# A change to a kernel

A Trainium2 kernel in Tile for eight cores. Each change is traced through the code before it is run; then its result is given, and at the end why.

## The inputs

From the reference program:

~~~python
D_MODEL = 1024
BATCH = 1
SEQ = 512
DEPTH = 1
D_MIX = D_MODEL
D_ATT = D_MIX // 2
D_HYENA = D_MIX - D_ATT
DIFF_HEAD_DIM = 64
V_HEAD_DIM = 2 * DIFF_HEAD_DIM
N_DIFF_HEADS = D_ATT // V_HEAD_DIM
N_HYENA_GROUPS = 8
HYENA_GROUP_DIM = D_HYENA // N_HYENA_GROUPS
D_IN = 3 * D_ATT + 3 * D_HYENA
HYENA_SHORT_CONV = 3
HYENA_EMB_DIM = 33
HYENA_FILTER_ORDER = 64
HYENA_DECAY_TARGET = 1e-2
HYENA_FAST_DECAY = 0.3
HYENA_SLOW_DECAY = 1.5
D_FF = 2816
REL_BUCKETS = 32
REL_MAX_DIST = 128
Q_BLOCK = 128
RMS_EPS = 1e-6
kernel_name = "hymba_diffattn_hyena_macaron_encoder"
F32 = jnp.float32
_drawn_inputs = setup_float32
def setup_float32(seed: int = 0) -> dict:
    key = jax.random.key(0)
    ks = iter(jax.random.split(key, 48))
    def nrm(shape, scale):
        return jax.random.normal(next(ks), shape, F32) * scale
    def gain(shape):
        return 1.0 + nrm(shape, 0.02)
    D, L, FO, E = D_MODEL, DEPTH, HYENA_FILTER_ORDER, HYENA_EMB_DIM
    return {
        "x": nrm((BATCH, SEQ, D), 1.0),
        "rel_bias": nrm((REL_BUCKETS, N_DIFF_HEADS), 0.2),
        "ffn1_norm": gain((L, D)),
        "ffn1_w_gate": nrm((L, D, D_FF), D ** -0.5),
        "ffn1_w_up": nrm((L, D, D_FF), D ** -0.5),
        "ffn1_w_down": nrm((L, D_FF, D), D_FF ** -0.5),
        "mix_norm": gain((L, D)),
        "w_in": nrm((L, D, D_IN), D ** -0.5),
        "lambda_q1": nrm((L, DIFF_HEAD_DIM), 0.1),
        "lambda_k1": nrm((L, DIFF_HEAD_DIM), 0.1),
        "lambda_q2": nrm((L, DIFF_HEAD_DIM), 0.1),
        "lambda_k2": nrm((L, DIFF_HEAD_DIM), 0.1),
        "diff_subln": gain((L, V_HEAD_DIM)),
        "hy_conv_w": nrm((L, HYENA_SHORT_CONV, 3 * D_HYENA), HYENA_SHORT_CONV ** -0.5),
        "hy_conv_b": nrm((L, 3 * D_HYENA), 0.02),
        "hy_f_w1": nrm((L, E, FO), E ** -0.5),
        "hy_f_b1": nrm((L, FO), 0.02),
        "hy_f_w2": nrm((L, FO, FO), FO ** -0.5),
        "hy_f_b2": nrm((L, FO), 0.02),
        "hy_f_w3": nrm((L, FO, FO), FO ** -0.5),
        "hy_f_b3": nrm((L, FO), 0.02),
        "hy_f_w4": nrm((L, FO, 2 * D_HYENA), FO ** -0.5),
        "hy_f_freq": gain((L, FO)),
        "hy_bias": nrm((L, D_HYENA), 1.0),
        "hy_out_norm": gain((L, D_HYENA)),
        "w_out": nrm((L, D_MIX, D), D_MIX ** -0.5),
        "ffn2_norm": gain((L, D)),
        "ffn2_w_gate": nrm((L, D, D_FF), D ** -0.5),
        "ffn2_w_up": nrm((L, D, D_FF), D ** -0.5),
        "ffn2_w_down": nrm((L, D_FF, D), D_FF ** -0.5),
        "final_norm": gain((D,)),
    }
def setup_float32(seed=0):
    import zlib
    import numpy as np
    out = dict(_drawn_inputs(seed))
    spreads = {}
    factors = {'ffn1_norm': 4.617,
     'lambda_k1': 8.0,
     'lambda_q2': 8.0,
     'diff_subln': 7.276,
     'hy_conv_b': 2.856,
     'hy_f_b1': 3.487,
     'hy_f_b2': 3.319,
     'hy_f_b3': 2.706,
     'hy_f_freq': 5.004,
     'hy_out_norm': 5.692,
     'ffn2_norm': 8.0,
     'final_norm': 2.777}
    for name, (base, spread) in spreads.items():
        noise = np.random.default_rng([zlib.crc32(name.encode()), seed]).standard_normal(out[name].shape)
        drawn = base * np.exp(spread * noise) if base else spread * noise
        out[name] = __import__('jax').numpy.asarray(drawn.astype(out[name].dtype))
    for name, factor in factors.items():
        out[name] = (out[name] * factor).astype(out[name].dtype)
    return out
def setup_inputs():
    return {k: jnp.asarray(v).astype(jnp.bfloat16) for k, v in setup_float32(0).items()}
~~~

## The kernel

This version passes the check below. Parts that the changes do not touch are left out, as marked.

~~~python
import math
import ml_dtypes
import numpy as np
import concourse.bass as bass
from concourse import mybir
from concourse.kernels.custom_comms import mesh
BF = mybir.dt.bfloat16
F32 = mybir.dt.float32
ACT = mybir.ActivationFunctionType
OP = mybir.AluOpType
AX = mybir.AxisListType
EPS = 1e-6
GROUPS = [list(range(8))]
LN_EXP = "natural_log_exp_and_others"
SILU = "silu_and_others"
def input_shard_spec():
    a = ("core_a", "core_b", "hbm")
    return {
        "ffn1_w_gate": (None, None, a),
        "ffn1_w_up": (None, None, a),
        "ffn1_w_down": (None, a, None),
        "ffn2_w_gate": (None, None, a),
        "ffn2_w_up": (None, None, a),
        "ffn2_w_down": (None, a, None),
        "hy_bias": (None, a),
        "hy_out_norm": (None, a),
    }
def _consts():
    bf = ml_dtypes.bfloat16
    n = np.arange(512)
    ang = 2 * np.pi * np.outer(n + 0.5, n + 0.5) / 1024
    cs = np.stack([np.cos(ang), np.sin(ang)]).astype(bf)
    L = 512
    t = np.linspace(0.0, 1.0, L, dtype=np.float32)[:, None]
    w = (2.0 * math.pi * np.arange(L, dtype=np.float32)[:, None] / L).astype(np.float32)
    f = np.linspace(1e-4, 15, 16, dtype=np.float32)[None, :]
    fw = (f * w).astype(np.float32)
    z = np.concatenate([t, np.cos(fw), -np.sin(fw)], axis=-1).astype(np.float32)
    zhi = z.astype(bf)
    zlo = (z - zhi.astype(np.float32)).astype(bf)
    zt = np.zeros((128, 512), bf)
    zt[0:33] = zhi.T
    zt[64:97] = zlo.T
    rel = np.arange(1024) - 511
    na = np.abs(rel)
    nf = np.maximum(na, 1).astype(np.float32)
    large = 8 + (np.log(nf / 8) / math.log(128 / 8) * 8).astype(np.int32)
    large = np.minimum(large, 15)
    bucket = np.where(rel > 0, 16, 0) + np.where(na < 8, na, large)
    oh = np.zeros((32, 1024), bf)
    oh[bucket, np.arange(1024)] = 1
    half = np.pi * (n + 0.5) / 1024
    cols = np.zeros((128, 12), np.float32)
    cols[:, 0:4] = (np.cos(half) / 512).reshape(4, 128).T
    cols[:, 4:8] = (np.sin(half) / 512).reshape(4, 128).T
    cols[:, 8:12] = -t[:, 0].reshape(4, 128).T
    max_decay = math.log(1e-2) / 0.3
    min_decay = math.log(1e-2) / 1.5
    deltas = np.abs(np.linspace(min_decay, max_decay, 512, dtype=np.float32))[None, :]
    ident = np.eye(128).astype(bf)
    flip = np.eye(128)[::-1].copy().astype(bf)
    return cs, zt, oh, cols, deltas, np.concatenate([ident, flip], axis=1)
I32 = mybir.dt.int32
def kernel(tc, ins, outs):
# ... lines 65 to 67 left out
    zt_d = nc.inline_tensor(zt_np, name="k_zt")
# ... lines 69 to 72 left out
    vec_d = nc.dram_tensor("bias_vec", [4, 1024], BF)
    seg = {"load": None, "insts": []}
    def order(a, b, sync=False):
        cls = mybir.DependencyClass.Sync if sync else mybir.DependencyClass.NoSync
        tc.add_manual_dep(a, b.name, mybir.DependencyInfo(cls, mybir.DependencyReason.DATA), reason="placed by hand")
    def ins_of(i):
        return getattr(i, "ins", i)
    def table(name):
        p = ins_of(nc.scalar.preload_act_table_set(name))
        for i in seg["insts"]:
            order(p, i)
        seg["load"], seg["insts"] = p, []
    def act(**kw):
        i = ins_of(nc.scalar.activation(**kw))
        order(i, seg["load"])
        seg["insts"].append(i)
        return i
    from contextlib import ExitStack
    with ExitStack() as st:
        cp = st.enter_context(tc.sbuf_pool(name="cp", bufs=1))
        wk = st.enter_context(tc.sbuf_pool(name="wk", bufs=2))
        w1p = st.enter_context(tc.sbuf_pool(name="w1p", bufs=1))
        pp = st.enter_context(tc.psum_pool(name="pp", bufs=8))
        TT, TS, STT = nc.vector.tensor_tensor, nc.vector.tensor_scalar, nc.vector.scalar_tensor_tensor
        mm = nc.tensor.matmul
        def ps(dtype=F32, n=512):
            return pp.tile([128, n], dtype, name="ps", tag="ps")
        hot = cp.tile([128, 512], BF, name="hot")
        nc.vector.memset(hot[:], 0.0)
        def warm(n, after=None, width=256):
            pt = ps()
            for _ in range(n):
                i = ins_of(mm(pt[:, 0:width], hot[:, 0:128], hot[:, 0:width], start=True, stop=True))
                if after is not None:
                    order(i, after)
        table(LN_EXP)
        xsrc = ins["x"][0].rearrange("(s h j) d -> h s j d", h=2, j=32)
        x = cp.tile([128, 4, 1024], BF, name="x")
        idn = cp.tile([128, 256], BF, name="idn")
        ident, flip = idn[:, 0:128], idn[:, 128:256]
        g1r = cp.tile([8, 128], BF, name="g1r")
        zt = cp.tile([128, 512], BF, name="zt")
        cols = cp.tile([128, 12], F32, name="cols")
        def load_x(eng, t):
            eng.dma_start(out=x[:, t, :], in_=xsrc[t // 2, 4 * (t % 2):4 * (t % 2) + 4])
        load_x(nc.sync, 0)
        nc.scalar.dma_start(out=idn[:], in_=idn_d[:, :])
        load_x(nc.sync, 1)
        nc.scalar.dma_start(out=g1r[:], in_=ins["ffn1_norm"][0].rearrange("(n p) -> n p", p=128))
        nc.scalar.dma_start(out=zt[:], in_=zt_d[:, :])
        ppid = nc.gpsimd.partition_id()
        va = cp.tile([4, 128], BF, name="va")
        for r, k in enumerate(["hy_f_b1", "hy_f_b2", "hy_f_b3", "hy_f_freq"]):
            nc.gpsimd.dma_start(out=va[r:r + 1, :].rearrange("p (a b) -> p a b", a=2),
                                in_=ins[k][:, :].unsqueeze(1).to_broadcast([1, 2, 64]))
        w1d = cp.tile([128, 2, 64], BF, name="w1d")
        nc.vector.memset(w1d[:], 0.0)
        wds = [w1d] + [cp.tile([128, 2, 64], BF, name=k) for k in ("w2d", "w3d")]
        for t, k, n in zip(wds, ("hy_f_w1", "hy_f_w2", "hy_f_w3"), (33, 64, 64)):
            for r in (0, 64):
                nc.gpsimd.dma_start(out=t[r:r + n], in_=ins[k][0].unsqueeze(1).to_broadcast([n, 2, 64]))
        w4d = cp.tile([128, 2, 64], BF, name="w4d")
        for r in (0, 64):
            nc.gpsimd.dma_start(out=w4d[r:r + 64], in_=ins["hy_f_w4"][0].rearrange("f (s c) -> f s c", s=2)[:, :, bass.ds(ppid * 64, 64)])
        def load_w(key, name):
            w = cp.tile([128, 8, 352], BF, name=name)
            nc.sync.dma_start(out=w[:], in_=ins[key][0].rearrange("(n p) d -> p n d", p=128))
            return w
        def load_d(p):
            wd = cp.tile([128, 3, 1024], BF, name=p + "wd")
            nc.sync.dma_start(out=wd[:, 0:2, :], in_=ins[p + "_w_down"][0, 0:256, :].rearrange("(n p) d -> p n d", p=128))
            nc.sync.dma_start(out=wd[:96, 2, :], in_=ins[p + "_w_down"][0, 256:352, :])
            return wd
        wgu1 = (load_w("ffn1_w_gate", "wg1"), load_w("ffn1_w_up", "wu1"))
        load_x(nc.sync, 2)
        load_x(nc.sync, 3)
# ... lines 149 to 152 left out
        rb = cp.tile([32, 4], BF, name="rb")
        nc.sync.dma_start(out=rb[:], in_=ins["rel_bias"][:, :])
        oh = cp.tile([32, 1024], BF, name="oh")
        nc.sync.dma_start(out=oh[:], in_=oh_d[:, :])
        xo = cp.tile([64, 1024], BF, name="xo")
        dl = cp.tile([128, 64], F32, name="dl")
        hb0 = cp.tile([1, 64], BF, name="hb0")
        vec = cp.tile([64, 128], BF, name="vec")
# ... lines 161 to 177 left out
        wm = cp.tile([128, 8, 576], BF, name="wm")
# ... lines 179 to 186 left out
        cs = cp.tile([128, 2, 4, 512], BF, name="cs")
# ... lines 188 to 191 left out
        eps = cp.tile([128, 1], F32, name="eps")
        nc.vector.memset(eps[:], EPS)
        ones_d = cp.tile([128, 128], BF, name="ones_d")
        nc.vector.memset(ones_d[:], 1.0 / 1024)
        ones_e = cp.tile([128, 128], BF, name="ones_e")
        nc.vector.memset(ones_e[:], 1.0 / 128)
        ones1 = cp.tile([128, 128], BF, name="ones1")
        nc.vector.memset(ones1[:], 1.0)
        bd64 = cp.tile([128, 128], BF, name="bd64")
        nc.vector.memset(bd64[:], 0.0)
        for c in (0, 64):
            nc.vector.memset(bd64[c:c + 64, c:c + 64], 1.0 / 64)
        def rsqrt(out, src, scale=1.0):
            act(out=out, in_=src, func=ACT.Ln, scale=scale, bias=eps[:])
            return act(out=out, in_=out, func=ACT.Exp, scale=-0.5)
        xT = [cp.tile([128, 8, 256], BF, name=f"xT{h}") for h in range(2)]
        def square_sum(t, ssq, on_act):
            junk = wk.tile([128, 1024], BF, name="junk")
            xi = x[:, t, :]
            if on_act:
                return ins_of(nc.scalar.activation(out=junk[:], in_=xi, func=ACT.Square, accum_out=ssq))
            return ins_of(STT(out=junk[:], in0=xi, scalar=1.0, in1=xi, op0=OP.mult, op1=OP.mult, accum_out=ssq))
        def stats(h, after=None):
            out = []
            for i in range(2):
                ssq = wk.tile([128, 1], F32, name="ssq")
# ... lines 218 to 220 left out
                rst = wk.tile([128, 1], F32, name="rst")
                rsqrt(rst[:], ssq[:], 1.0 / 1024)
                dgx = cp.tile([128, 128], BF, name=f"dgx{h}{i}")
# ... lines 224 to 226 left out
        def trans(h, dgx, nwarm):
            for i in range(2):
                for b in range(2):
                    pt = ps()
                    for d in range(4):
                        last = mm(pt[:, d * 128:(d + 1) * 128], x[:, 2 * h + i, (4 * b + d) * 128:(4 * b + d + 1) * 128], dgx[i][:], start=True, stop=True)
                    if i == 1 and b == 1:
                        for d in range(4):
                            evac = nc.scalar.activation(out=xT[h][:, 4 * b + d, i * 128:(i + 1) * 128], in_=pt[:, d * 128:(d + 1) * 128],
                                                 func=ACT.Copy, scale=g1c[:, 4 * b + d:4 * b + d + 1])
                    else:
                        TT(out=xT[h][:, 4 * b:4 * b + 4, i * 128:(i + 1) * 128], in0=pt[:].rearrange("p (d t) -> p d t", d=4),
                           in1=g1c[:, 4 * b:4 * b + 4].unsqueeze(2).to_broadcast([128, 4, 128]), op=OP.mult)
                if nwarm:
                    warm(nwarm, ins_of(last))
            return ins_of(evac)
        MW = (128, 128, 96)
        def gate_up(w, mov, m, h, between=None):
            mw = MW[m]
            pgu = []
            for ww in w:
                pt = ps()
                for k in range(8):
                    mm(pt[:mw, 0:256], ww[:, k, m * 128:m * 128 + mw], mov(k), start=k == 0, stop=k == 7)
                pgu.append(pt)
                if between is not None and len(pgu) == 1:
                    between()
            s = wk.tile([128, 256], BF, name="silu")
            act(out=s[:mw], in_=pgu[0][:mw, 0:256], func=ACT.Silu)
            TT(out=h[:mw, m, :], in0=pgu[1][:mw, 0:256], in1=s[:mw], op=OP.mult)
        def hidden():
            return wk.tile([128, 3, 256], BF, name="hid")
        def down(wd, h, name, stream):
            y = wk.tile([128, 8, 8, 32], BF, name="y")
            r = wk.tile([128, 8, 256], BF, name="yr")
            for b in range(4):
                pt = ps()
                for e in range(2):
                    d = 2 * b + e
                    for m in range(3):
                        last = mm(pt[:, e * 256:(e + 1) * 256], wd[:MW[m], m, d * 128:(d + 1) * 128], h[:MW[m], m, :], start=m == 0, stop=m == 2)
                dst, src = y[:, :, 2 * b:2 * b + 2, :], pt[:].rearrange("p (e s j) -> p s e j", e=2, s=8)
                if b % 2:
                    nc.scalar.copy(out=dst, in_=src)
                else:
                    nc.vector.tensor_copy(out=dst, in_=src)
            mesh.tile_mesh_alltoall_device(tc, r[:], y[:].rearrange("p s d t -> p s (d t)"), replica_groups=GROUPS, stream=stream)
            return r, ins_of(last)
        def reduce_add(r, res, out):
            pt = ps()
            for i in range(8):
                last = mm(pt[:, 0:256], ident, r[:, i, :], start=i == 0, stop=i == 7)
            reduce_add.mm = ins_of(last)
            return ins_of(STT(out=out, in0=pt[:, 0:256].rearrange("p (a b) -> p a b", a=8), scalar=0.5, in1=res, op0=OP.mult, op1=OP.add))
        def norm(xx, gcol, out, nh):
            sq = wk.tile([128, nh, 8, 32], BF, name=f"sq{nh}")
            sqi = ins_of(nc.scalar.activation(out=sq[:], in_=xx, func=ACT.Square))
            if norm.root is not None:
                order(sqi, norm.root)
            pm = ps()
            n = nh * 32
            for d in range(8):
                norm.last = mm(pm[:, 0:n], ones_d[:], sq[:, :, d, :], start=d == 0, stop=d == 7)
            xg = wk.tile([128, nh, 8, 32], F32, name=f"xg{nh}")
            for h in range(nh):
                TT(out=xg[:, h], in0=xx[:, h], in1=gcol.unsqueeze(2).to_broadcast([128, 8, 32]), op=OP.mult)
            rs = wk.tile([128, nh, 32], F32, name=f"rs{nh}")
            norm.root = rsqrt(rs[:].rearrange("p a b -> p (a b)"), pm[:, 0:n])
            for h in range(nh):
                last = TT(out=out[h], in0=xg[:, h], in1=rs[:, h].unsqueeze(1).to_broadcast([128, 8, 32]), op=OP.mult)
            return ins_of(last)
        norm.root = None
        def gather(h, out, stream):
            mesh.tile_mesh_allgather_device(tc, out.rearrange("p r d t -> p r (d t)"), h.rearrange("p d t -> p (d t)"),
                                            "R p f -> S p R f", replica_groups=GROUPS, stream=stream)
        warm(8, width=512)
        pg = ps(BF, 1024)
        nc.tensor.transpose(pg[:, 0:8], g1r[:, :], ident[0:8, 0:8])
        g1c = cp.tile([128, 8], F32, name="g1c")
        nc.vector.tensor_copy(out=g1c[:], in_=pg[:, 0:8])
        dgA = stats(0)
        evacA = trans(0, dgA, 5)
        dgB = stats(1, evacA)
        table(SILU)
        mov1 = [lambda k, h=h: xT[h][:, k, :] for h in range(2)]
        hA, hB = hidden(), hidden()
        MAGIC = 12582912.0
        def mlp(l, cur):
            pt = ps()
            mm(pt[:], wds[l][:].rearrange("p a b -> p (a b)"), cur[:], start=True, stop=True)
            tt = w1p.tile([128, 512], F32, name="tt")
            TS(out=tt[:], in0=pt[:], scalar1=fs[:], scalar2=fb[:, l:l + 1], op0=OP.mult, op1=OP.add)
            kk = w1p.tile([128, 512], F32, name="kk")
            TS(out=kk[:], in0=tt[:], scalar1=MAGIC, scalar2=-MAGIC, op0=OP.add, op1=OP.add)
            TT(out=tt[:], in0=tt[:], in1=kk[:], op=OP.subtract)
            a = w1p.tile([128, 512], F32, name="sina")
            act(out=a[:], in_=tt[:], func=ACT.Sin, scale=6.283185)
            nx = w1p.tile([128, 512], BF, name="nx")
            nc.scalar.copy(out=nx[:], in_=a[:])
            TT(out=nx[64:128], in0=a[64:128], in1=nx[64:128], op=OP.subtract)
            return nx
        mids = []
        gate_up(wgu1, mov1[0], 0, hA)
        gate_up(wgu1, mov1[0], 1, hA)
        pg = ps(BF, 1024)
        nc.tensor.transpose(pg[:, 0:4], va[:, :], ident[0:4, 0:4])
        fv = cp.tile([128, 4], F32, name="fv")
        nc.vector.tensor_copy(out=fv[:], in_=pg[:, 0:4])
        fs = cp.tile([128, 1], F32, name="fs")
        TS(out=fs[:], in0=fv[:, 3:4], scalar1=1.0 / (2 * math.pi), scalar2=None, op0=OP.mult)
        fb = cp.tile([128, 3], F32, name="fb")
        TS(out=fb[:], in0=fv[:, 0:3], scalar1=fs[:], scalar2=None, op0=OP.mult)
        cur = mlp(0, zt)
        gate_up(wgu1, mov1[0], 2, hA)
        trans(1, dgB, 0)
        gate_up(wgu1, mov1[1], 0, hB, between=lambda: mids.append(mlp(1, cur)))
        cur = mids[0]
        rA, _ = down(wd1, hA, "A", "a")
        cur = mlp(2, cur)
        bv = cp.tile([4, 1024], BF, name="bv")
        for i in range(2):
            pt = ps()
            mm(pt[0:4, :], rb[:], oh[:, i * 512:(i + 1) * 512], start=True, stop=True)
            nc.scalar.copy(out=bv[:, i * 512:(i + 1) * 512], in_=pt[0:4, :])
        nc.sync.dma_start(out=vec_d[:, :], in_=bv[:])
        bias = cp.tile([128, 2, 512], BF, name="bias")
        for qt in range(2):
            base = head * 1024 + (511 - 64 * 7 - 32 * qt - 15) - (pid % 2) * 16
            nc.sync.dma_start(out=bias[:, qt, :], in_=bass.AP(vec_d, base, [[64, 8], [1, 16], [1, 512]]))
        gate_up(wgu1, mov1[1], 1, hB)
        xoT = cp.tile([128, 2, 8, 32], F32, name="xoT")
        po = ps(BF, 1024)
        for d in range(8):
            nc.tensor.transpose(po[:, d * 64:(d + 1) * 64], xo[:, d * 128:(d + 1) * 128], ident[0:64, 0:64])
        nc.scalar.copy(out=xoT[:], in_=po[:, 0:512].rearrange("p (d h j) -> p h d j", d=8, h=2))
        pg = ps(BF, 1024)
        nc.tensor.transpose(pg[:, 0:64], vec[:, :], ident[0:64, 0:64])
        vc = cp.tile([128, 64], F32, name="vc")
        nc.vector.tensor_copy(out=vc[:], in_=pg[:, 0:64])
        gmc, g2c, gfc = (vc[:, 8 * i:8 * i + 8] for i in range(3))
        x1 = cp.tile([128, 2, 8, 32], F32, name="x1")
        hm = cp.tile([128, 2, 8, 8, 32], BF, name="agath")
        hs = [cp.tile([128, 8, 32], BF, name=f"hs{h}") for h in range(2)]
        gate_up(wgu1, mov1[1], 2, hB, between=lambda: reduce_add(rA, xoT[:, 0], x1[:, 0]))
        table(LN_EXP)
        ph = ps()
        for i in range(4):
            mm(ph[:, i * 128:(i + 1) * 128], cur[:, i * 128:(i + 1) * 128], w4d[:].rearrange("p a b -> p (a b)"), start=True, stop=True)
        dec = cp.tile([128, 4, 64], F32, name="dec")
        for i in range(4):
            act(out=dec[:, i, :], in_=dl[:], func=ACT.Exp, scale=cols[:, 8 + i:9 + i])
        hd = cp.tile([128, 4, 2, 64], F32, name="hd")
        for s in range(2):
            TT(out=hd[:, :, s, :], in0=ph[:].rearrange("p (i s c) -> p i s c", i=4, s=2)[:, :, s, :], in1=dec[:], op=OP.mult)
        nc.vector.memset(hd[0:1, 0, 1, :], 0.0)
        TT(out=hd[0:1, 0, 0, :], in0=hd[0:1, 0, 0, :], in1=hb0[:], op=OP.add)
        pm_t = cp.tile([128, 4, 2, 64], BF, name="pm_t")
        TT(out=pm_t[:, :, 0, :], in0=hd[:, :, 0, :], in1=hd[:, :, 1, :], op=OP.add)
        TT(out=pm_t[:, :, 1, :], in0=hd[:, :, 0, :], in1=hd[:, :, 1, :], op=OP.subtract)
        rB, lastB = down(wd1, hB, "B", "b")
        norm(x1[:, 0:1], gmc, [hs[0][:]], 1)
        gather(hs[0][:], hm[:, 0], "a")
        fc = [ps(), ps()]
        for s in range(2):
            for f in range(4):
                for t in range(4):
                    kdft = ins_of(mm(fc[s][:, f * 128:(f + 1) * 128], cs[:, s, t, f * 128:(f + 1) * 128],
                                     pm_t[:, t].rearrange("p a b -> p (a b)"), start=t == 0, stop=t == 3))
        x1b = reduce_add(rB, xoT[:, 1], x1[:, 1])
        warm(7, reduce_add.mm)
        after = norm(x1[:, 1:2], gmc, [hs[1][:]], 1)
        gather(hs[1][:], hm[:, 1], "b")
        woa = cp.tile([128, 4, 1024], BF, name="woa")
        woh = cp.tile([128, 4, 1024], BF, name="woh")
        wg2 = cp.tile([128, 8, 352], BF, name="wg2")
        wu2 = cp.tile([128, 8, 352], BF, name="wu2")
        wd2 = cp.tile([128, 3, 1024], BF, name="wd2")
        for o, src in ((woh[:], ins["w_out"][0, 512:1024, :].rearrange("(n p) d -> p n d", p=128)),
                       (woa[:], ins["w_out"][0, 0:512, :].rearrange("(n p) d -> p n d", p=128)),
                       (wg2[:], ins["ffn2_w_gate"][0].rearrange("(n p) d -> p n d", p=128)),
                       (wu2[:], ins["ffn2_w_up"][0].rearrange("(n p) d -> p n d", p=128)),
                       (wd2[:, 0:2], ins["ffn2_w_down"][0, 0:256, :].rearrange("(n p) d -> p n d", p=128)),
                       (wd2[:96, 2, :], ins["ffn2_w_down"][0, 256:352, :])):
            order(ins_of(nc.sync.dma_start(out=o, in_=src)), after, sync=True)
        wgu2 = (wg2, wu2)
        lf = cp.tile([128, 2], F32, name="lf")
        nc.vector.memset(lf[:], 0.0)
        lh = cp.tile([128, 4], BF, name="lh")
        for i in range(2):
            TT(out=lf[0:64, i:i + 1], in0=vc[0:64, 34 + 2 * i:35 + 2 * i], in1=vc[0:64, 35 + 2 * i:36 + 2 * i], op=OP.mult)
        nc.vector.tensor_copy(out=lh[:, 0:2], in_=lf[:])
        TT(out=lh[:, 2:4], in0=lf[:], in1=lh[:, 0:2], op=OP.subtract)
        pl = ps()
        mm(pl[:, 0:2], ones1[:], lh[:, 0:2], start=True, stop=False)
        mm(pl[:, 0:2], ones1[:], lh[:, 2:4], start=False, stop=True)
        ls = cp.tile([128, 2], F32, name="ls")
        act(out=ls[:], in_=pl[:, 0:2], func=ACT.Exp)
        nlam = cp.tile([128, 1], F32, name="nlam")
        TS(out=nlam[:], in0=ls[:, 0:1], scalar1=0.2, scalar2=None, op0=OP.add)
        TT(out=nlam[:], in0=ls[:, 1:2], in1=nlam[:], op=OP.subtract)
        gs = cp.tile([128, 1], F32, name="gs")
        TS(out=gs[:], in0=vc[:, 33:34], scalar1=0.8, scalar2=None, op0=OP.mult)
        dg = cp.tile([128, 3, 128], BF, name="dg")
        for i in range(3):
            TS(out=dg[:, i], in0=ident, scalar1=vc[:, 24 + i:25 + i], scalar2=None, op0=OP.mult)
        dgb = cp.tile([128, 128], BF, name="dgb")
        TS(out=dgb[:], in0=ident, scalar1=vc[:, 27:28], scalar2=None, op0=OP.mult)
        dg0 = cp.tile([64, 3, 64], BF, name="dg0")
        for i in range(3):
            TS(out=dg0[:, i], in0=idn[0:64, 0:64], scalar1=vc[0:64, 28 + i:29 + i], scalar2=None, op0=OP.mult)
        zA = cp.tile([128, 514], BF, name="zA")
        z0 = cp.tile([64, 514], BF, name="z0")
        kT = cp.tile([128, 512], BF, name="kT")
        vT = cp.tile([128, 512], BF, name="vT")
        qT = cp.tile([128, 256], BF, name="qT")
        nc.vector.memset(zA[:], 0.0)
        nc.vector.memset(z0[:], 0.0)
        def proj(lo, w, mv, n=256):
            pt = ps()
            for k in range(8):
                proj.last = ins_of(mm(pt[:w, 0:n], wm[:, k, lo:lo + w], mv(k), start=k == 0, stop=k == 7))
            return pt
        def nat(ap, h):
            return ap.rearrange("p (r h j) -> p h r j", h=2, j=32)[:, h]
        def spread(dst, pt, w, h, on_act):
            dst, src = nat(dst, h), pt[:w, 0:256].rearrange("p (r j) -> p r j", j=32)
            if on_act:
                nc.scalar.copy(out=dst, in_=src)
            else:
                nc.vector.tensor_copy(out=dst, in_=src)
        movm = [lambda k, h=h: hm[:, h, :, k, :] for h in range(2)]
        qhalf = nc.tensor.partition_id() % 2
        def proj_z(h):
            spread(zA[:, 1:513], proj(384, 128, movm[h]), 128, h, True)
        def proj_k(h):
            spread(kT[:], proj(0, 128, movm[h]), 128, h, False)
        def proj_0(h):
            spread(z0[:, 1:513], proj(512, 64, movm[h]), 64, h, True)
        def proj_v(h):
            spread(vT[:], proj(256, 128, movm[h]), 128, h, False)
            return proj.last
        def proj_q(h):
            pq = proj(128, 128, lambda k: hm[:, h, :, k, bass.ds(qhalf * 16, 16)], 128)
            TS(out=qT[:, h * 128:(h + 1) * 128], in0=pq[:, 0:128], scalar1=0.125, scalar2=None, op0=OP.mult)
        sc = [cp.tile([128, 4, 2, 64], F32, name=f"sc{s}") for s in range(2)]
        for s in range(2):
            nc.scalar.copy(out=sc[s][:].rearrange("p a b c -> p (a b c)"), in_=fc[s][:])
        kr = cp.tile([128, 4, 64], F32, name="kr")
        ki = cp.tile([128, 4, 64], F32, name="ki")
        for f in range(4):
            cf, sf = cols[:, f:f + 1], cols[:, 4 + f:5 + f]
            t1 = wk.tile([128, 2, 64], F32, name="t1")
            order(ins_of(TS(out=t1[:, 0], in0=sc[1][:, f, 0], scalar1=sf, scalar2=None, op0=OP.mult)), x1b)
            TS(out=t1[:, 1], in0=sc[1][:, f, 1], scalar1=cf, scalar2=None, op0=OP.mult)
            STT(out=kr[:, f], in0=sc[0][:, f, 0], scalar=cf, in1=t1[:, 0], op0=OP.mult, op1=OP.add)
            STT(out=ki[:, f], in0=sc[0][:, f, 1], scalar=sf, in1=t1[:, 1], op0=OP.mult, op1=OP.subtract)
        proj_z(0)
        proj_q(0)
        proj_k(0)
        proj_0(0)
        last = proj_v(0)
        warm(6, last)
        proj_z(1)
        proj_q(1)
        sm = cp.tile([128, 4], F32, name="sm")
        nm = cp.tile([128, 4], F32, name="nm")
        rc = cp.tile([128, 4], F32, name="rc")
        P = [[cp.tile([128, 512], BF, name=f"P{qt}{c}") for c in range(2)] for qt in range(2)]
        def scores(qt, c):
            pt = ps()
            mm(pt[:], flip, bias[:, qt, :], start=True, stop=False)
            mm(pt[:], qT[c * 64:(c + 1) * 64, qt * 128:(qt + 1) * 128], kT[c * 64:(c + 1) * 64, :], start=False, stop=True)
            return qt, c, pt
        def soft(qt, c, pt):
            j = qt * 2 + c
            nc.vector.tensor_reduce(out=nm[:, j:j + 1], in_=pt[:], axis=AX.X, op=OP.max, negate=True)
            act(out=P[qt][c][:], in_=pt[:], func=ACT.Exp, bias=nm[:, j:j + 1], accum_out=sm[:, j:j + 1])
        aT = cp.tile([128, 4, 256], BF, name="aT")
        def weights(qt):
            c0 = 2 * qt
            nc.vector.reciprocal(out=rc[:, c0:c0 + 2], in_=sm[:, c0:c0 + 2])
            TT(out=rc[:, c0 + 1:c0 + 2], in0=rc[:, c0 + 1:c0 + 2], in1=nlam[:], op=OP.mult)
            dr = wk.tile([128, 2, 128], BF, name="dr")
            nc.scalar.activation(out=dr[:, 0], in_=ident, func=ACT.Copy, scale=rc[:, c0:c0 + 1])
            TS(out=dr[:, 1], in0=ident, scalar1=rc[:, c0 + 1:c0 + 2], scalar2=None, op0=OP.mult)
            pt = ps()
            for kb in range(4):
                for c in range(2):
                    last = mm(pt[:, kb * 128:(kb + 1) * 128], P[qt][c][:, kb * 128:(kb + 1) * 128], dr[:, c], start=c == 0, stop=c == 1)
            weights.mm = ins_of(last)
            (nc.vector.tensor_copy if qt else nc.scalar.copy)(
                out=aT[:].rearrange("p k (s q j) -> p q k s j", s=8, q=2)[:, qt], in_=pt[:].rearrange("p (k s j) -> p k s j", k=4, s=8))
        proj_k(1)
        pu = ps()
        for t in range(4):
            for i in range(3):
                mm(pu[:, t * 128:(t + 1) * 128], zA[:, t * 128 + i:t * 128 + i + 128], dg[:, i], start=i == 0, stop=False)
            mm(pu[:, t * 128:(t + 1) * 128], ones1[:], dgb[:], start=False, stop=True)
        puv = pu[:].rearrange("p (t s c) -> p t s c", t=4, s=2)
        u1 = cp.tile([128, 4, 64], BF, name="u1")
        nc.scalar.copy(out=u1[:], in_=puv[:, :, 0, :])
        vx = cp.tile([128, 4, 64], BF, name="vx")
        TT(out=vx[:], in0=puv[:, :, 1, :], in1=u1[:], op=OP.mult)
        soft(*scores(0, 0))
        soft(*scores(0, 1))
        pU = ps()
        for s in range(2):
            for f in range(4):
                o = (s * 4 + f) * 64
                for t in range(4):
                    mm(pU[:, o:o + 64], cs[:, s, t, f * 128:(f + 1) * 128], vx[:, t, :], start=t == 0, stop=t == 3)
        s10 = scores(1, 0)
        proj_0(1)
        uc, us = pU[:, 0:256], pU[:, 256:512]
        krf, kif = kr[:].rearrange("p a b -> p (a b)"), ki[:].rearrange("p a b -> p (a b)")
        ym = [w1p.tile([128, 256], BF, name=f"ym{i}") for i in range(4)]
        yf = cp.tile([128, 2, 256], BF, name="yf")
        TT(out=ym[0][:], in0=uc, in1=krf, op=OP.mult)
        TT(out=ym[1][:], in0=us, in1=kif, op=OP.mult)
        TT(out=yf[:, 0], in0=ym[0][:], in1=ym[1][:], op=OP.add)
        TT(out=ym[2][:], in0=us, in1=krf, op=OP.mult)
        TT(out=ym[3][:], in0=uc, in1=kif, op=OP.mult)
        TT(out=yf[:, 1], in0=ym[2][:], in1=ym[3][:], op=OP.subtract)
        s11 = scores(1, 1)
        pu0 = ps()
        for b in range(2):
            for i in range(3):
                mm(pu0[64 * b:64 * b + 64, 0:256], dg0[:, i], z0[:, 256 * b + i:256 * b + i + 256], start=i == 0, stop=i == 2)
        u0 = cp.tile([128, 256], F32, name="u0")
        nc.scalar.activation(out=u0[:], in_=pu0[:, 0:256], func=ACT.Identity, bias=vc[:, 31:32])
        py = ps()
        for s in range(2):
            for f in range(4):
                for b in range(2):
                    mm(py[64 * b:64 * b + 64, 0:256], yf[:, s, f * 64:(f + 1) * 64], cs[:, s, f, 256 * b:256 * b + 256], start=s + f == 0, stop=s + f == 4)
        proj_v(1)
        yx = cp.tile([128, 256], F32, name="yx")
        TT(out=yx[:], in0=py[:, 0:256], in1=u0[:], op=OP.mult)
        ysq = cp.tile([128, 256], BF, name="ysq")
        nc.scalar.activation(out=ysq[:], in_=yx[:], func=ACT.Square)
        soft(*s10)
        weights(0)
        pn = ps()
        mm(pn[:, 0:256], bd64[:], ysq[:], start=True, stop=True)
        soft(*s11)
        yr = cp.tile([128, 256], F32, name="yrs")
        act(out=yr[:], in_=pn[:, 0:256], func=ACT.Ln, bias=eps[:])
        act(out=yr[:], in_=yr[:], func=ACT.Exp, scale=-0.5)
        mh = cp.tile([64, 8, 64], BF, name="mh")
        for b in range(2):
            sl = slice(64 * b, 64 * b + 64)
            STT(out=mh[:, 4 * b:4 * b + 4, :].rearrange("p a b -> p (a b)"), in0=yx[sl], scalar=vc[sl, 32:33], in1=yr[sl], op0=OP.mult, op1=OP.mult)
        rh = cp.tile([128, 8, 64], BF, name="rh")
        mesh.tile_mesh_alltoall_device(tc, rh[0:64], mh[:], replica_groups=GROUPS, stream="a")
        pv = ps(BF, 1024)
        for t in range(4):
            nc.tensor.transpose(pv[:, t * 128:(t + 1) * 128], vT[:, t * 128:(t + 1) * 128], ident)
        v = cp.tile([128, 4, 128], BF, name="v")
        nc.vector.tensor_copy(out=v[:].rearrange("p a b -> p (a b)"), in_=pv[:, 0:512])
        weights(1)
        warm(4, weights.mm)
# ... lines 588 to 590 left out
        osq = cp.tile([128, 256], BF, name="osq")
# ... lines 592 to 594 left out
        orr = cp.tile([128, 256], F32, name="orr")
# ... lines 596 to 599 left out
        nc.scalar.copy(out=rhv[64:128, :, 0], in_=rhv[0:64, :, 1])
        ma = cp.tile([128, 8, 32], BF, name="ma")
        STT(out=ma[:].rearrange("p a b -> p (a b)"), in0=pO[:, 0:256], scalar=gs[:], in1=orr[:], op0=OP.mult, op1=OP.mult)
        ra = cp.tile([128, 8, 32], BF, name="ra")
        mesh.tile_mesh_alltoall_device(tc, ra[:], ma[:], replica_groups=GROUPS, stream="b")
        rav = ra[:].rearrange("p (h a) (q j) -> p h q a j", a=2, q=2)
        x2 = cp.tile([128, 2, 8, 32], F32, name="x2")
        def wout(w, mov, nk, res, dst):
            px = ps()
            for d in range(8):
                for k in range(nk):
                    last = mm(px[:, d * 64:(d + 1) * 64], w[:, k, d * 128:(d + 1) * 128], mov[:, k], start=k == 0, stop=k == nk - 1)
            for h in range(2):
                TT(out=dst[:, h], in0=px[:].rearrange("p (d h j) -> p h d j", d=8, h=2)[:, h], in1=res[:, h], op=OP.add)
            return ins_of(last)
        x2h = cp.tile([128, 2, 8, 32], F32, name="x2h")
        wout(woh, rhv[:, :, 0], 4, x1, x2h)
        lastW = wout(woa, rav, 4, x2h, x2)
        h2 = cp.tile([128, 2, 8, 8, 32], BF, name="agath")
        hs2 = [cp.tile([128, 8, 32], BF, name=f"hs2{h}") for h in range(2)]
# ... lines 620 to 625 left out
        hA, hB = hidden(), hidden()
        x3 = cp.tile([128, 2, 8, 32], F32, name="x3")
        def finish(h, r):
            reduce_add(r, x2[:, h], x3[:, h])
            yo = wk.tile([128, 8, 32], BF, name="yo")
# ... lines 631 to 635 left out
            yt = wk.tile([128, 256], BF, name="yt")
            nc.vector.tensor_copy(out=yt[:], in_=ptt[:, 0:256])
            ya = cp.tile([128, 8, 256], BF, name=f"ya{h}", tag=f"xT{h}")
# ... lines 639 to 645 left out
        rA, _ = down(wd2, hA, "A", "a")
# ... lines 647 to 653 left out
~~~

## The check

Each version is built for the chip and then run in the instruction-level simulator with its race detector on. The run must end, and the outputs must be finite and agree with the reference within bounds. A version can fail by a data race, a semaphore race, a deadlock, NaN or inf, wrong values, a read of memory that it has not written, or a refusal by the build. The simulator fills memory that was never written with NaN and refuses most reads of bytes that still belong to an earlier tile. Tile gives a tile its slot at its first write; tiles of one tag take their slots in the order in which the code first writes them, while other ready work may be reordered; a deadlock over slots is found when the kernel is built.

## Change 1, to the kernel above

~~~diff
--- before.py
+++ after.py
@@ -38,9 +38,10 @@
     z = np.concatenate([t, np.cos(fw), -np.sin(fw)], axis=-1).astype(np.float32)
     zhi = z.astype(bf)
     zlo = (z - zhi.astype(np.float32)).astype(bf)
-    zt = np.zeros((128, 512), bf)
-    zt[0:33] = zhi.T
-    zt[64:97] = zlo.T
+    zt = np.zeros((128, 2, 256), bf)
+    for b in range(2):
+        zt[64 * b:64 * b + 33, 0] = zhi[256 * b:256 * b + 256].T
+        zt[64 * b:64 * b + 33, 1] = zlo[256 * b:256 * b + 256].T
     rel = np.arange(1024) - 511
     na = np.abs(rel)
     nf = np.maximum(na, 1).astype(np.float32)
@@ -111,7 +112,7 @@
         idn = cp.tile([128, 256], BF, name="idn")
         ident, flip = idn[:, 0:128], idn[:, 128:256]
         g1r = cp.tile([8, 128], BF, name="g1r")
-        zt = cp.tile([128, 512], BF, name="zt")
+        zt = cp.tile([128, 2, 256], BF, name="zt")
         cols = cp.tile([128, 12], F32, name="cols")
         def load_x(eng, t):
             eng.dma_start(out=x[:, t, :], in_=xsrc[t // 2, 4 * (t % 2):4 * (t % 2) + 4])
@@ -119,21 +120,21 @@
         nc.scalar.dma_start(out=idn[:], in_=idn_d[:, :])
         load_x(nc.sync, 1)
         nc.scalar.dma_start(out=g1r[:], in_=ins["ffn1_norm"][0].rearrange("(n p) -> n p", p=128))
-        nc.scalar.dma_start(out=zt[:], in_=zt_d[:, :])
+        nc.scalar.dma_start(out=zt[:], in_=zt_d[:, :, :])
         ppid = nc.gpsimd.partition_id()
         va = cp.tile([4, 128], BF, name="va")
         for r, k in enumerate(["hy_f_b1", "hy_f_b2", "hy_f_b3", "hy_f_freq"]):
             nc.gpsimd.dma_start(out=va[r:r + 1, :].rearrange("p (a b) -> p a b", a=2),
                                 in_=ins[k][:, :].unsqueeze(1).to_broadcast([1, 2, 64]))
-        w1d = cp.tile([128, 2, 64], BF, name="w1d")
-        nc.vector.memset(w1d[:], 0.0)
-        wds = [w1d] + [cp.tile([128, 2, 64], BF, name=k) for k in ("w2d", "w3d")]
+        wds = [cp.tile([128, 128], BF, name=k) for k in ("w1d", "w2d", "w3d")]
         for t, k, n in zip(wds, ("hy_f_w1", "hy_f_w2", "hy_f_w3"), (33, 64, 64)):
+            nc.vector.memset(t[:], 0.0)
             for r in (0, 64):
-                nc.gpsimd.dma_start(out=t[r:r + n], in_=ins[k][0].unsqueeze(1).to_broadcast([n, 2, 64]))
-        w4d = cp.tile([128, 2, 64], BF, name="w4d")
+                nc.gpsimd.dma_start(out=t[r:r + n, r:r + 64], in_=ins[k][0])
+        w4d = cp.tile([128, 2, 2, 64], BF, name="w4d")
+        nc.vector.memset(w4d[:], 0.0)
         for r in (0, 64):
-            nc.gpsimd.dma_start(out=w4d[r:r + 64], in_=ins["hy_f_w4"][0].rearrange("f (s c) -> f s c", s=2)[:, :, bass.ds(ppid * 64, 64)])
+            nc.gpsimd.dma_start(out=w4d[r:r + 64, r // 64], in_=ins["hy_f_w4"][0].rearrange("f (s c) -> f s c", s=2)[:, :, bass.ds(ppid * 64, 64)])
         def load_w(key, name):
             w = cp.tile([128, 8, 352], BF, name=name)
             nc.sync.dma_start(out=w[:], in_=ins[key][0].rearrange("(n p) d -> p n d", p=128))
@@ -253,7 +254,7 @@
                     between()
             s = wk.tile([128, 256], BF, name="silu")
             act(out=s[:mw], in_=pgu[0][:mw, 0:256], func=ACT.Silu)
-            TT(out=h[:mw, m, :], in0=pgu[1][:mw, 0:256], in1=s[:mw], op=OP.mult)
+            return ins_of(TT(out=h[:mw, m, :], in0=pgu[1][:mw, 0:256], in1=s[:mw], op=OP.mult))
         def hidden():
             return wk.tile([128, 3, 256], BF, name="hid")
         def down(wd, h, name, stream):
@@ -313,19 +314,19 @@
         MAGIC = 12582912.0
         def mlp(l, cur):
             pt = ps()
-            mm(pt[:], wds[l][:].rearrange("p a b -> p (a b)"), cur[:], start=True, stop=True)
-            tt = w1p.tile([128, 512], F32, name="tt")
-            TS(out=tt[:], in0=pt[:], scalar1=fs[:], scalar2=fb[:, l:l + 1], op0=OP.mult, op1=OP.add)
-            kk = w1p.tile([128, 512], F32, name="kk")
+            for p in range(2):
+                mm(pt[:, 0:256], wds[l][:], cur[:, p, :], start=p == 0, stop=p == 1)
+            tt = w1p.tile([128, 256], F32, name="tt")
+            nc.scalar.activation(out=tt[:], in_=pt[:, 0:256], func=ACT.Identity, scale=fs[:], bias=fb[:, l:l + 1])
+            kk = w1p.tile([128, 256], F32, name="kk")
             TS(out=kk[:], in0=tt[:], scalar1=MAGIC, scalar2=-MAGIC, op0=OP.add, op1=OP.add)
             TT(out=tt[:], in0=tt[:], in1=kk[:], op=OP.subtract)
-            a = w1p.tile([128, 512], F32, name="sina")
+            a = w1p.tile([128, 256], F32, name="sina")
             act(out=a[:], in_=tt[:], func=ACT.Sin, scale=6.283185)
-            nx = w1p.tile([128, 512], BF, name="nx")
-            nc.scalar.copy(out=nx[:], in_=a[:])
-            TT(out=nx[64:128], in0=a[64:128], in1=nx[64:128], op=OP.subtract)
+            nx = wk.tile([128, 2, 256], BF, name="nx")
+            nc.scalar.copy(out=nx[:, 0], in_=a[:])
+            TT(out=nx[:, 1], in0=a[:], in1=nx[:, 0], op=OP.subtract)
             return nx
-        mids = []
         gate_up(wgu1, mov1[0], 0, hA)
         gate_up(wgu1, mov1[0], 1, hA)
         pg = ps(BF, 1024)
@@ -339,10 +340,9 @@
         cur = mlp(0, zt)
         gate_up(wgu1, mov1[0], 2, hA)
         trans(1, dgB, 0)
-        gate_up(wgu1, mov1[1], 0, hB, between=lambda: mids.append(mlp(1, cur)))
-        cur = mids[0]
+        gate_up(wgu1, mov1[1], 0, hB)
+        cur = mlp(1, cur)
         rA, _ = down(wd1, hA, "A", "a")
-        cur = mlp(2, cur)
         bv = cp.tile([4, 1024], BF, name="bv")
         for i in range(2):
             pt = ps()
@@ -354,6 +354,7 @@
             base = head * 1024 + (511 - 64 * 7 - 32 * qt - 15) - (pid % 2) * 16
             nc.sync.dma_start(out=bias[:, qt, :], in_=bass.AP(vec_d, base, [[64, 8], [1, 16], [1, 512]]))
         gate_up(wgu1, mov1[1], 1, hB)
+        cur = mlp(2, cur)
         xoT = cp.tile([128, 2, 8, 32], F32, name="xoT")
         po = ps(BF, 1024)
         for d in range(8):
@@ -367,22 +368,26 @@
         x1 = cp.tile([128, 2, 8, 32], F32, name="x1")
         hm = cp.tile([128, 2, 8, 8, 32], BF, name="agath")
         hs = [cp.tile([128, 8, 32], BF, name=f"hs{h}") for h in range(2)]
-        gate_up(wgu1, mov1[1], 2, hB, between=lambda: reduce_add(rA, xoT[:, 0], x1[:, 0]))
+        part = []
+        hid = gate_up(wgu1, mov1[1], 2, hB, between=lambda: part.append(reduce_add(rA, xoT[:, 0], x1[:, 0])))
+        order(part[0], hid)
         table(LN_EXP)
         ph = ps()
         for i in range(4):
-            mm(ph[:, i * 128:(i + 1) * 128], cur[:, i * 128:(i + 1) * 128], w4d[:].rearrange("p a b -> p (a b)"), start=True, stop=True)
+            for p in range(2):
+                mm(ph[:, i * 128:(i + 1) * 128], cur[:, p, (i % 2) * 128:(i % 2 + 1) * 128], w4d[:, i // 2].rearrange("p a b -> p (a b)"),
+                   start=p == 0, stop=p == 1)
         dec = cp.tile([128, 4, 64], F32, name="dec")
         for i in range(4):
             act(out=dec[:, i, :], in_=dl[:], func=ACT.Exp, scale=cols[:, 8 + i:9 + i])
         hd = cp.tile([128, 4, 2, 64], F32, name="hd")
         for s in range(2):
-            TT(out=hd[:, :, s, :], in0=ph[:].rearrange("p (i s c) -> p i s c", i=4, s=2)[:, :, s, :], in1=dec[:], op=OP.mult)
+            order(ins_of(TT(out=hd[:, :, s, :], in0=ph[:].rearrange("p (i s c) -> p i s c", i=4, s=2)[:, :, s, :], in1=dec[:], op=OP.mult)), hid)
         nc.vector.memset(hd[0:1, 0, 1, :], 0.0)
-        TT(out=hd[0:1, 0, 0, :], in0=hd[0:1, 0, 0, :], in1=hb0[:], op=OP.add)
+        order(ins_of(TT(out=hd[0:1, 0, 0, :], in0=hd[0:1, 0, 0, :], in1=hb0[:], op=OP.add)), hid)
         pm_t = cp.tile([128, 4, 2, 64], BF, name="pm_t")
-        TT(out=pm_t[:, :, 0, :], in0=hd[:, :, 0, :], in1=hd[:, :, 1, :], op=OP.add)
-        TT(out=pm_t[:, :, 1, :], in0=hd[:, :, 0, :], in1=hd[:, :, 1, :], op=OP.subtract)
+        order(ins_of(TT(out=pm_t[:, :, 0, :], in0=hd[:, :, 0, :], in1=hd[:, :, 1, :], op=OP.add)), hid)
+        order(ins_of(TT(out=pm_t[:, :, 1, :], in0=hd[:, :, 0, :], in1=hd[:, :, 1, :], op=OP.subtract)), hid)
         rB, lastB = down(wd1, hB, "B", "b")
         norm(x1[:, 0:1], gmc, [hs[0][:]], 1)
         gather(hs[0][:], hm[:, 0], "a")
@@ -413,27 +418,27 @@
         nc.vector.memset(lf[:], 0.0)
         lh = cp.tile([128, 4], BF, name="lh")
         for i in range(2):
-            TT(out=lf[0:64, i:i + 1], in0=vc[0:64, 34 + 2 * i:35 + 2 * i], in1=vc[0:64, 35 + 2 * i:36 + 2 * i], op=OP.mult)
-        nc.vector.tensor_copy(out=lh[:, 0:2], in_=lf[:])
-        TT(out=lh[:, 2:4], in0=lf[:], in1=lh[:, 0:2], op=OP.subtract)
+            order(ins_of(TT(out=lf[0:64, i:i + 1], in0=vc[0:64, 34 + 2 * i:35 + 2 * i], in1=vc[0:64, 35 + 2 * i:36 + 2 * i], op=OP.mult)), hid)
+        order(ins_of(nc.vector.tensor_copy(out=lh[:, 0:2], in_=lf[:])), hid)
+        order(ins_of(TT(out=lh[:, 2:4], in0=lf[:], in1=lh[:, 0:2], op=OP.subtract)), hid)
         pl = ps()
         mm(pl[:, 0:2], ones1[:], lh[:, 0:2], start=True, stop=False)
         mm(pl[:, 0:2], ones1[:], lh[:, 2:4], start=False, stop=True)
         ls = cp.tile([128, 2], F32, name="ls")
         act(out=ls[:], in_=pl[:, 0:2], func=ACT.Exp)
         nlam = cp.tile([128, 1], F32, name="nlam")
-        TS(out=nlam[:], in0=ls[:, 0:1], scalar1=0.2, scalar2=None, op0=OP.add)
-        TT(out=nlam[:], in0=ls[:, 1:2], in1=nlam[:], op=OP.subtract)
+        order(ins_of(TS(out=nlam[:], in0=ls[:, 0:1], scalar1=0.2, scalar2=None, op0=OP.add)), hid)
+        order(ins_of(TT(out=nlam[:], in0=ls[:, 1:2], in1=nlam[:], op=OP.subtract)), hid)
         gs = cp.tile([128, 1], F32, name="gs")
-        TS(out=gs[:], in0=vc[:, 33:34], scalar1=0.8, scalar2=None, op0=OP.mult)
+        order(ins_of(TS(out=gs[:], in0=vc[:, 33:34], scalar1=0.8, scalar2=None, op0=OP.mult)), hid)
         dg = cp.tile([128, 3, 128], BF, name="dg")
         for i in range(3):
-            TS(out=dg[:, i], in0=ident, scalar1=vc[:, 24 + i:25 + i], scalar2=None, op0=OP.mult)
+            order(ins_of(TS(out=dg[:, i], in0=ident, scalar1=vc[:, 24 + i:25 + i], scalar2=None, op0=OP.mult)), hid)
         dgb = cp.tile([128, 128], BF, name="dgb")
-        TS(out=dgb[:], in0=ident, scalar1=vc[:, 27:28], scalar2=None, op0=OP.mult)
+        order(ins_of(TS(out=dgb[:], in0=ident, scalar1=vc[:, 27:28], scalar2=None, op0=OP.mult)), hid)
         dg0 = cp.tile([64, 3, 64], BF, name="dg0")
         for i in range(3):
-            TS(out=dg0[:, i], in0=idn[0:64, 0:64], scalar1=vc[0:64, 28 + i:29 + i], scalar2=None, op0=OP.mult)
+            order(ins_of(TS(out=dg0[:, i], in0=idn[0:64, 0:64], scalar1=vc[0:64, 28 + i:29 + i], scalar2=None, op0=OP.mult)), hid)
         zA = cp.tile([128, 514], BF, name="zA")
         z0 = cp.tile([64, 514], BF, name="z0")
         kT = cp.tile([128, 512], BF, name="kT")
@@ -477,7 +482,7 @@
             cf, sf = cols[:, f:f + 1], cols[:, 4 + f:5 + f]
             t1 = wk.tile([128, 2, 64], F32, name="t1")
             order(ins_of(TS(out=t1[:, 0], in0=sc[1][:, f, 0], scalar1=sf, scalar2=None, op0=OP.mult)), x1b)
-            TS(out=t1[:, 1], in0=sc[1][:, f, 1], scalar1=cf, scalar2=None, op0=OP.mult)
+            order(ins_of(TS(out=t1[:, 1], in0=sc[1][:, f, 1], scalar1=cf, scalar2=None, op0=OP.mult)), x1b)
             STT(out=kr[:, f], in0=sc[0][:, f, 0], scalar=cf, in1=t1[:, 0], op0=OP.mult, op1=OP.add)
             STT(out=ki[:, f], in0=sc[0][:, f, 1], scalar=sf, in1=t1[:, 1], op0=OP.mult, op1=OP.subtract)
         proj_z(0)
@@ -485,9 +490,6 @@
         proj_k(0)
         proj_0(0)
         last = proj_v(0)
-        warm(6, last)
-        proj_z(1)
-        proj_q(1)
         sm = cp.tile([128, 4], F32, name="sm")
         nm = cp.tile([128, 4], F32, name="nm")
         rc = cp.tile([128, 4], F32, name="rc")
@@ -500,15 +502,15 @@
         def soft(qt, c, pt):
             j = qt * 2 + c
             nc.vector.tensor_reduce(out=nm[:, j:j + 1], in_=pt[:], axis=AX.X, op=OP.max, negate=True)
-            act(out=P[qt][c][:], in_=pt[:], func=ACT.Exp, bias=nm[:, j:j + 1], accum_out=sm[:, j:j + 1])
+            return act(out=P[qt][c][:], in_=pt[:], func=ACT.Exp, bias=nm[:, j:j + 1], accum_out=sm[:, j:j + 1])
         aT = cp.tile([128, 4, 256], BF, name="aT")
         def weights(qt):
             c0 = 2 * qt
             nc.vector.reciprocal(out=rc[:, c0:c0 + 2], in_=sm[:, c0:c0 + 2])
             TT(out=rc[:, c0 + 1:c0 + 2], in0=rc[:, c0 + 1:c0 + 2], in1=nlam[:], op=OP.mult)
             dr = wk.tile([128, 2, 128], BF, name="dr")
-            nc.scalar.activation(out=dr[:, 0], in_=ident, func=ACT.Copy, scale=rc[:, c0:c0 + 1])
-            TS(out=dr[:, 1], in0=ident, scalar1=rc[:, c0 + 1:c0 + 2], scalar2=None, op0=OP.mult)
+            for c in range(2):
+                TS(out=dr[:, c], in0=ident, scalar1=rc[:, c0 + c:c0 + c + 1], scalar2=None, op0=OP.mult)
             pt = ps()
             for kb in range(4):
                 for c in range(2):
@@ -517,6 +519,8 @@
             (nc.vector.tensor_copy if qt else nc.scalar.copy)(
                 out=aT[:].rearrange("p k (s q j) -> p q k s j", s=8, q=2)[:, qt], in_=pt[:].rearrange("p (k s j) -> p k s j", k=4, s=8))
         proj_k(1)
+        proj_z(1)
+        proj_q(1)
         pu = ps()
         for t in range(4):
             for i in range(3):
@@ -547,6 +551,8 @@
         TT(out=ym[2][:], in0=us, in1=krf, op=OP.mult)
         TT(out=ym[3][:], in0=uc, in1=kif, op=OP.mult)
         TT(out=yf[:, 1], in0=ym[2][:], in1=ym[3][:], op=OP.subtract)
+        weights(0)
+        soft(*s10)
         s11 = scores(1, 1)
         pu0 = ps()
         for b in range(2):
@@ -563,12 +569,10 @@
         yx = cp.tile([128, 256], F32, name="yx")
         TT(out=yx[:], in0=py[:, 0:256], in1=u0[:], op=OP.mult)
         ysq = cp.tile([128, 256], BF, name="ysq")
-        nc.scalar.activation(out=ysq[:], in_=yx[:], func=ACT.Square)
-        soft(*s10)
-        weights(0)
+        ysqi = ins_of(nc.scalar.activation(out=ysq[:], in_=yx[:], func=ACT.Square))
         pn = ps()
         mm(pn[:, 0:256], bd64[:], ysq[:], start=True, stop=True)
-        soft(*s11)
+        order(soft(*s11), ysqi)
         yr = cp.tile([128, 256], F32, name="yrs")
         act(out=yr[:], in_=pn[:, 0:256], func=ACT.Ln, bias=eps[:])
         act(out=yr[:], in_=yr[:], func=ACT.Exp, scale=-0.5)
~~~

### Trace

1. The diff, in order.
 - `_consts`: `zt` becomes (128, 2, 256), a 256-step half per 64-row block, hi and lo on the middle axis.
 - Loads: `zt` tile and DMA in 3-D; `w1d`, `w2d`, `w3d` become [128,128], memset, then DMA to diagonal blocks; `w4d` becomes [128,2,2,64], memset, two DMAs.
 - `gate_up` returns its last TT.
 - `mlp`: two accumulating matmuls, ScalarE Identity for the affine step, 256-wide tiles, `nx` in `wk` (2 slots).
 - Calls: `mlp(1)` after a gate_up, `mlp(2)` after the next.
 - `order(part[0], hid)` and many `order(..., hid)`.
 - `ph`: two matmuls per 128 time steps.
 - `t1` half 1 ordered after `x1b`.
 - `warm(6, last)` removed; `proj_z(1)`, `proj_q(1)` after `proj_k(1)`.
 - `weights`: both `dr` halves on VectorE; `weights(0)` and `soft(*s10)` moved up; `soft(*s11)` ordered after `ysqi`.

2. Does the new `zt` fit? `zhi[256*b:256*b+256].T` is (33,256) and `zt[64*b:64*b+33, 0]` is (33,256). For b=0, rows 0..32; for b=1, rows 64..96. Other rows are zero from `np.zeros`. The inline tensor takes this shape from `zt_np`; lines 65 to 67 that unpack it are left out, but the return expression is unchanged. `zt_d[:, :, :]` matches [128,2,256].

3. Are all weight bytes written? `nc.vector.memset(t[:], 0.0)` covers each matrix, then `t[r:r + n, r:r + 64]` takes [33,64] or [64,64] from `ins[k][0]`. For w1, r=64: rows 64..96, columns 64..127. Memset and DMA overlap in one tile, so Tile's write-after-write tracking orders them. `w4d[r:r + 64, r // 64]` is [64,2,64], equal to the sliced source. The off-diagonal blocks are zeros.

4. Does `mlp` still compute the filter? Trip p=0: `wds[l][:]` [128,128] with `cur[:, 0, :]` [128,256] into `pt[:, 0:256]`, start True. Trip p=1: the lo half, start False, stop True. Output rows 0..63 are W^T(hi+lo) for times 0..255, rows 64..127 for 256..511. Before, the duplicated weights summed hi rows and lo rows over K, so the sum is the same. One bank holds 1 KiB of it, with one start per group. `va` repeats each vector twice over 128 columns, so `fs` and `fb` hold the right value on both row blocks.

5. Is the Identity activation legal there? It computes scale*in+bias with fp32 [128,1] operands, PSUM in, SBUF fp32 out. That equals the old TS. It is not tied to a table load, and now runs in the SILU segment; the Trainium skill's ScalarE page lists identity and copy as cheap functions in every set. The range reduction, Sin in the SILU segment and the split follow as before. `nx[:, 0]` and `nx[:, 1]` are both written in full on 128 partitions, so the next matmul reads no unwritten bytes.

6. Slots of `nx`, tag in `wk`, two slots: mlp(0) takes 0, mlp(1) takes 1, mlp(2) takes 0. The last needs mlp(1)'s matmuls to have read slot 0, and mlp(2)'s own matmuls read slot 1 first anyway. `tt`, `kk`, `sina` have one slot each and die inside each call; they shrink by 1 KiB each, while `nx` gains 1 KiB and `w4d` 256 bytes. No space pressure arises.

7. `ph` by hand. i=0: `cur[:, p, 0:128]`, `w4d[:, 0]`, whose rows 64..127 are zero: times 0..127. i=1: columns 128..255, times 128..255. i=2: columns 0..127 with `w4d[:, 1]`, whose rows 0..63 are zero: times 256..383. i=3: 384..511. This agrees with `cols[:, 8 + i]` and with time 0 at `hd[0:1, 0, ...]`. Each group's pair is finished before the next start in the same bank, so a cleared written-bit hurts no open sum.

8. Can `order(part[0], hid)` close a cycle? `order(a, b)` makes a follow b: `table` uses `order(p, i)` to put the load after earlier activations. Here a, the `reduce_add` STT, is traced before b, the up-projection's TT. Does b need a? `hid` reads `pgu[1]` and `s`, writes `hB`; none derives from `x1`. PSUM tiles of tag `ps`: gate 1, reduce 2, up 3, `ph` 4, down 5 to 8, norm 9, `fc[0]` 10. Tile 3 does not need tile 2's slot; tile 10 follows `hid`. The up matmuls may sit behind the reduce matmuls on TensorE, but these wait for the exchange only, not for the STT. Both endpoints are VectorE, so a NoSync edge fixes queue order. No cycle is visible; how the scheduler treats an edge to a later-traced instruction is not printed.

9. The other `hid` edges go from later code to `hid`, all on VectorE: `hd`, `pm_t`, `lf`, `lh`, `nlam`, `gs`, `dg`, `dgb`, `dg0`. `hid` reads none of these. The `x1b` edges likewise point backwards.

10. Moved projections: `pu` reads `zA`, written by `proj_z(0)` and `proj_z(1)`, both still before it. `scores(0, c)` reads `kT` after both `proj_k` and `qT[:, 0:128]` from `proj_q(0)`; `scores(1, c)` reads the half written by `proj_q(1)`, earlier. The removed `warm` output was read by nobody, and `last` has no later printed use.

11. `weights(0)` early: it reads `sm[:, 0:2]`, `P[0][c]` and `nlam`, all written in earlier code. Both `dr` halves are bf16 from `ident` with fp32 scalars. Tiles: s00 1, s01 2, pU 3, s10 4, proj_0 5, weights 6, s11 7, pu0 8, py 9, proj_v 10, pn 11, pv 12. Tile 9 can take the slot that soft(0,0) frees, 10 that of soft(0,1), 11 that of the `ym` reads of pU, 12 that of soft of s10; all are earlier in the code. `soft(*s11)` waits on `ysqi`, which needs py in a free slot, not s11's. The chain ends without return.

12. Weighing: values, shapes and initialised bytes all follow through, and no slot ring closes. The riskiest new item is the forward edge `order(part[0], hid)`; it is closed by `hid` reading only `pgu[1]` and `s`. A refusal or deadlock there is the remaining doubt. Forecast: it passes.

Verdict before the run: it passes the check (chance of passing: 83 in 100).

### Result

The version passed the check.

## Why change 1 passed

A near version failed with a data race:

~~~text
concourse.bass_interp.WorkerRaceCondition: Worker process crashed during simulation: 1 (exit code 1), 2 (exit code 1), 3 (exit code 1), 4 (exit code 1), 5 (exit code 1), 6 (exit code 1), 7 (exit code 1)
[cut]
~~~

From that version to this one:

~~~diff
--- before.py
+++ after.py
@@ -132,7 +132,8 @@
             for r in (0, 64):
                 nc.gpsimd.dma_start(out=t[r:r + n, r:r + 64], in_=ins[k][0])
-        w4d = cp.tile([128, 2, 64], BF, name="w4d")
+        w4d = cp.tile([128, 2, 2, 64], BF, name="w4d")
+        nc.vector.memset(w4d[:], 0.0)
         for r in (0, 64):
-            nc.gpsimd.dma_start(out=w4d[r:r + 64], in_=ins["hy_f_w4"][0].rearrange("f (s c) -> f s c", s=2)[:, :, bass.ds(ppid * 64, 64)])
+            nc.gpsimd.dma_start(out=w4d[r:r + 64, r // 64], in_=ins["hy_f_w4"][0].rearrange("f (s c) -> f s c", s=2)[:, :, bass.ds(ppid * 64, 64)])
         def load_w(key, name):
             w = cp.tile([128, 8, 352], BF, name=name)
@@ -374,7 +375,6 @@
         ph = ps()
         for i in range(4):
-            sl = slice(64 * (i // 2), 64 * (i // 2) + 64)
             for p in range(2):
-                mm(ph[:, i * 128:(i + 1) * 128], cur[sl, p, (i % 2) * 128:(i % 2 + 1) * 128], w4d[sl].rearrange("p a b -> p (a b)"),
+                mm(ph[:, i * 128:(i + 1) * 128], cur[:, p, (i % 2) * 128:(i % 2 + 1) * 128], w4d[:, i // 2].rearrange("p a b -> p (a b)"),
                    start=p == 0, stop=p == 1)
         dec = cp.tile([128, 4, 64], F32, name="dec")
~~~

The easiest place to break was `ph`, a single PSUM tile of 512 fp32 columns, so one 2 KiB bank, filled by eight matmuls. The new `cur` keeps times 0 to 255 on partitions 0 to 63 and times 256 to 511 on 64 to 127. The near version contracted each half alone, with `cur[sl, ...]` and `w4d[sl]`: i = 0, 1 used the row tile at 0, and i = 2, 3 the row tile at 64. Both wrote all four quadrants of the `ph` bank.

The deciding rule comes from the Trainium skill's PSUM page: different row tiles of one tiling mode may not write one PSUM bank × quadrant at once, and software must order them. Tile leaves two TensorE instructions in queue order only, which does not cover row tiles.

The near run ended in `WorkerRaceCondition`. Its message names no pair, but the differing lines change only `w4d` and these matmuls, of which i = 1 against i = 2 is the likely pair.

The passing version contracts all 128 partitions with `cur[:, p, ...]` and `w4d[:, i // 2]`, so every matmul into `ph` has the same row span. `nc.vector.memset(w4d[:], 0.0)` makes the other half's rows contribute zero, so the values hold. The kernel before the change also used the full `cur[:, i * 128:(i + 1) * 128]`.

On a chip. No chip run of this version is shown, and a pass in the simulator leaves that open.

The trace in hindsight. The forecast was right. Step 7 decided the values of `ph`: "whose rows 64..127 are zero" holds, and the four time ranges recount correctly. It tested the bank only for written bits, however, and did not ask which PE rows each matmul uses, so the risk that the near version met was not examined.



Step 12 ranked `order(part[0], hid)` as riskiest. Step 8 left the scheduler's treatment of that edge to a later-traced instruction as a guess; the pass shows that it builds and runs to the end. Step 2 rested partly on the left-out unpacking of the constants, which the pass also settles for the check.

To carry over. When a contraction is split over partition halves, check whether matmuls on different PE row tiles write one PSUM bank, even at disjoint columns. Zero-padding the moving operand (here `w4d`) to the full 128 rows keeps one row span and the same sum.
